# A change to a kernel

A Trainium2 kernel in raw Bass. Each change is traced through the code before it is run; then its result is given, and at the end why.

## The inputs

From the reference program:

~~~python
D_MODEL = 2048
BATCH = 1
SEQ = 256
DEPTH = 2
CHUNK = 64
Q_BLOCK = 128
N_MIXERS = 2
MLA_HEADS = 16
Q_LORA = 512
KV_LORA = 512
NOPE_DIM = 128
ROPE_DIM = 64
V_DIM = 128
ROPE_THETA = 10000.0
SB_HEADS = 16
SB_HEAD_DIM = D_MODEL // SB_HEADS
N_MEM = 256
MEM_HEADS = 4
MEM_HEAD_DIM = 128
D_FF = 5632
CONV_W = 3
EPS = 1e-6
N_A = (DEPTH + 1) // 2
N_B = DEPTH // 2
kernel_name = "hybrid_mla_stickbreaking_convffn_trunk"
_drawn_inputs = setup_inputs
def setup_inputs(seed: int = 0) -> dict:
    key = jax.random.key(seed)
    ks = jax.random.split(key, 24)
    f32 = jnp.float32
    def w(k, shape, fan_in):
        return jax.random.normal(k, shape, f32) * (fan_in ** -0.5)
    def gain(k, shape):
        return 1.0 + 0.01 * jax.random.normal(k, shape, f32)
    D = D_MODEL
    return {
        "x": jax.random.normal(ks[0], (BATCH, SEQ, D), f32),
        "mem": jax.random.normal(ks[1], (BATCH, N_MEM, D), f32),
        "positions": jnp.broadcast_to(jnp.arange(SEQ, dtype=jnp.int32), (BATCH, SEQ)),
        "norm_mix": gain(ks[2], (DEPTH, D)),
        "norm_mem_q": gain(ks[3], (DEPTH, D)),
        "norm_mem_kv": gain(ks[4], (DEPTH, D)),
        "norm_ffn": gain(ks[5], (DEPTH, D)),
        "norm_final": gain(ks[6], (D,)),
        "mla_w_down": w(ks[7], (N_A, D, Q_LORA + KV_LORA + ROPE_DIM), D),
        "mla_q_norm": gain(ks[8], (N_A, Q_LORA)),
        "mla_w_uq": w(ks[9], (N_A, Q_LORA, MLA_HEADS * (NOPE_DIM + ROPE_DIM)), Q_LORA),
        "mla_kv_norm": gain(ks[10], (N_A, KV_LORA)),
        "mla_w_ukv": w(ks[11], (N_A, KV_LORA, MLA_HEADS * (NOPE_DIM + V_DIM)), KV_LORA),
        "mla_w_o": w(ks[12], (N_A, MLA_HEADS * V_DIM, D), MLA_HEADS * V_DIM),
        "sb_w_qkv": w(ks[13], (N_B, D, 3 * SB_HEADS * SB_HEAD_DIM), D),
        "sb_w_o": w(ks[14], (N_B, SB_HEADS * SB_HEAD_DIM, D), SB_HEADS * SB_HEAD_DIM),
        "mem_w_q": w(ks[15], (DEPTH, D, MEM_HEADS * MEM_HEAD_DIM), D),
        "mem_w_kv": w(ks[16], (DEPTH, D, 2 * MEM_HEADS * MEM_HEAD_DIM), D),
        "mem_w_o": w(ks[17], (DEPTH, MEM_HEADS * MEM_HEAD_DIM, D), MEM_HEADS * MEM_HEAD_DIM),
        "ffn_w_in": w(ks[18], (DEPTH, D, 2 * D_FF), D),
        "ffn_conv_w": w(ks[19], (DEPTH, CONV_W, 2 * D_FF), CONV_W),
        "ffn_conv_b": 0.02 * jax.random.normal(ks[20], (DEPTH, 2 * D_FF), f32),
        "ffn_w_out": w(ks[21], (DEPTH, D_FF, D), D_FF),
    }
def setup_inputs(seed=0):
    import zlib
    import numpy as np
    out = dict(_drawn_inputs(seed))
    spreads = {}
    factors = {'norm_mix': 8.0,
     'norm_mem_q': 8.0,
     'norm_mem_kv': 8.0,
     'norm_ffn': 5.396,
     'norm_final': 5.573,
     'mla_q_norm': 8.0,
     'mla_kv_norm': 8.0,
     'ffn_conv_b': 2.817}
    for name, (base, spread) in spreads.items():
        noise = np.random.default_rng([zlib.crc32(name.encode()), seed]).standard_normal(out[name].shape)
        drawn = base * np.exp(spread * noise) if base else spread * noise
        out[name] = __import__('jax').numpy.asarray(drawn.astype(out[name].dtype))
    for name, factor in factors.items():
        out[name] = (out[name] * factor).astype(out[name].dtype)
    return out
~~~

## The kernel

This version passes the check below. Parts that the changes do not touch are left out, as marked.

~~~python
import math
from contextlib import ExitStack
import numpy as np
import concourse.bass as bass
from concourse import mybir
D_MODEL, TOK, DEPTH = 2048, 256, 2
HEADS, HEAD_DIM, ROPE = 16, 128, 64
LORA = 512
MEM_HEADS = 4
D_FF = 5632
EPS = 1e-6
THETA = 10000.0
CHUNK = 64
P = 128
KT = D_MODEL // P
LT = LORA // P
FT = D_FF // P
# ... lines 18 to 24 left out
NORMS = ["mix0", "memq0", "memkv0", "ffn0", "mix1", "memq1", "memkv1", "ffn1", "final"]
GAIN = {n: i * KT for i, n in enumerate(NORMS)}
GAIN["cq"] = len(NORMS) * KT
# ... lines 28 to 34 stand in the diff
LAST_WHOLE = 3
def two_sums(phase):
    return phase == "out1_3"
def stream_plan():
    plan, length, at, chunk_end = {}, {}, [0, 0, 0], []
    def phase(name, units, chunks, tiles):
        plan[name] = tuple(at)
        length[name] = units
        for _ in range(units):
            at[1] += chunks
            chunk_end.append(at[1])
        at[0] += units
        at[2] += 0 if in_one_part(name) else tiles
    for layer in range(DEPTH):
        if layer == 0:
            phase("cq", 8, 4, 4)
            phase("ckv", 8, 4, 4)
# ... lines 52 to 107 left out
def build(nc, stream, x_in, mem_in, pos_in, cols_in, mats_in, masks_in, out):
# ... lines 109 to 111 left out
    with ctx:
        def sb(name, shape, dt=f32):
            return ctx.enter_context(nc.sbuf_tensor(name, shape, dt))
        def sem(name):
            return ctx.enter_context(nc.semaphore(name))
# ... lines 117 to 142 left out
        rstd_q, rstd_kv = part(TOK + 2), part(TOK + 2)
# ... lines 144 to 150 left out
        norm_v, norm_t = sb_w[:, 0:TOK + 2], sb_sp[:, 0:TOK + 2]
# ... lines 152 to 162 left out
        cols = sb("cols", [P, N_COLS])
        mats = sb("mats", [P, 5, P])
        masks = sb("masks", [P, 4 * P + 2 * CHUNK], bf16)
        rstd_x = sb("rstd_x", [P, TOK + 2])
        rstd_m = sb("rstd_m", [P, TOK + 2])
# ... lines 168 to 175 left out
        banks = [ctx.enter_context(nc.psum_tensor(f"bank{i}", [P, 512], f32)) for i in range(8)]
# ... lines 177 to 194 left out
        stat_done = sem("stat_done")
        mean_ready = sem("mean_ready")
        log_ready, root_ready = sem("log_ready"), sem("root_ready")
# ... lines 198 to 234 left out
        NORM = {n: i for i, n in enumerate(
# ... lines 236 to 249 left out
        def half(g):
            return 4 if g % 2 else 0
        KEYS_AT = {("cq", 7): (0, 1), ("ckv", 0): (2, 3), ("ckv", 1): (4,), ("ckv", 2): (5,), ("ckv", 3): (6,), ("ckv", 4): (7,),
                   ("ckv", 5): (8, 9), ("ckv", 6): (10, 11), ("ckv", 7): (12,), ("memk0", 0): (13,), ("memk0", 1): (14,), ("memk0", 2): (15,)}
        MEMORY_STAT = [7, 3]
# ... lines 255 to 275 left out
        STICK_Z, STICK_OUT, STICK_STAT = 0, 2, 3
# ... lines 277 to 297 left out
        def _(pool):
# ... lines 299 to 303 left out
            def sum_squares(norm, n, count, tile):
                if n == 0:
                    if NORM[norm]:
                        pool.wait_ge(stat_done, NORM[norm])
# ... lines 308 to 328 left out
            def latent_square(name, n):
                pool.wait_ge(latent_ready, (name == "ckv") * LT + n + 1)
                sum_squares(name, n, LT, latent[:, (name == "ckv") * LT + n, :])
            def mem_square(k):
                pool.wait_ge(mem_squared, k + 1)
                nc.gpsimd.tensor_tensor(rstd_m[:, 0:TOK], rstd_m[:, 0:TOK], square_slot(None, k), ALU.add).then_inc(mem_summed, 1)
# ... lines 335 to 355 left out
            for n in range(LT):
                latent_square("ckv", n)
# ... lines 358 to 367 left out
            x_norm("mix1")
# ... lines 369 to 371 left out
            x_norm("final", KT - 4)
        @block.scalar
        def _(a):
# ... lines 375 to 382 left out
            def take_low(t, bank, chunk, at=HERE):
                a.wait_ge(chunks_done, at.chunk(chunk))
# ... lines 385 to 394 stand in the diff
                nc.scalar.activation(dst, src, ACT.Identity, scale=cols[:, gain:gain + 1], bias=0.0).then_inc(done, 1)
            def first_keys(phase, l):
                for k in KEYS_AT.get((phase, l), ()):
# ... lines 398 to 403 left out
                    nc.scalar.activation(square_slot(rstd_m[:, 0:TOK], k), mem_ring[:, k // 4 % 2, k % 4, :], ACT.Square).then_inc(mem_squared, 1)
            def first_hi(n):
                a.wait_ge(x_landed[x_lot(n)], 16)
                operand_hi(h[:, n, 0:TOK], x[:, n, :], GAIN["mix0"] + n)
# ... lines 408 to 410 left out
            def x_hi(norm, n):
                a.wait_ge(x_ready, X0[norm] + n + 1)
                if norm != "final":
                    operand_hi(h[:, n, 0:TOK], x[:, n, :], GAIN[norm] + n)
                else:
                    if n >= KT - 4:
                        nc.scalar.activation(last_squares(n), x[:, n, :], ACT.Square).then_inc(last_squared, 1)
                    nc.scalar.activation(gained[:, n, :], x[:, n, :], ACT.Identity,
                                         scale=cols[:, GAIN[norm] + n:GAIN[norm] + n + 1], bias=0.0).then_inc(final_gained, 1)
# ... lines 420 to 431 left out
            def exps(s, segs, scale, bank, at=HERE, to=probs, behind=0):
# ... lines 433 to 435 left out
                for i, (lo, hi) in enumerate(segs):
                    ins = nc.scalar.activation(to[:, lo:hi], banks[bank][:, lo:hi], ACT.Exp, scale=scale,
                                               bias=neg_top[:, i:i + 1], accum_out=total[:, i:i + 1])
                ins.then_inc(exp_done, 1)
            def copy_pt(s, width, bank, at=HERE, to=probs_t):
                a.wait_ge(pt_done, at.head(s + 1))
                nc.scalar.activation(to[:, 0:width], banks[bank][:, 0:width], ACT.Copy).then_inc(pt_copied, 1)
            def head_hi(o, dst, bank, at=HERE):
                a.wait_ge(pv_done, at.head(o + 1))
                nc.scalar.activation(dst, banks[bank][:, 0:TOK], ACT.Copy).then_inc(o_hi, 1)
# ... lines 446 to 449 left out
            a.dma_start(cols[:, 0:KT], cols_in[:, 0:KT]).then_inc(gain_landed, 16)
# ... lines 451 to 456 left out
            v0 = PLAN["cq"][0]
            for l in range(8):
                split(v0 + l + AHEAD)
                if l == 2:
                    a.dma_start(rope_a.bitcast(i32), pos_in).then_inc(pos_landed, 16)
                    a.dma_start(mats[:, :, :], mats_in).then_inc(consts_landed, 16)
                    a.dma_start(cols[:, KT:N_COLS], cols_in[:, KT:N_COLS]).then_inc(consts_landed, 16)
# ... lines 464 to 469 left out
                first_keys("cq", l)
            v0, _, t0 = PLAN["ckv"]
# ... lines 472 to 478 stand in the diff
                    operand_hi(act[:, HEADS + n, 0:TOK], latent[:, n, :], GAIN["cq"] + n)
                first_keys("ckv", l)
            def ckv_hi(n):
                a.wait_ge(latent_ready, LT + n + 1)
                operand_hi(act[:, HEADS + LT + n, 0:TOK], latent[:, LT + n, :], GAIN["ckv"] + n)
            for l in range(8):
                split(PLAN["memk0"][0] + l + AHEAD)
# ... lines 486 to 494 stand in the diff
                    a.wait_ge(angle_ready, 1)
                    nc.scalar.activation(sin, rope_a, ACT.Sin)
                    nc.scalar.activation(cos, rope_a, ACT.Sin, scale=0.5).then_inc(trig_ready, 1)
# ... lines 498 to 530 left out
            def stick_softplus(b, at):
                a.wait_ge(z_done, at.head(b + 1))
                nc.scalar.activation(sb_w, banks[STICK_Z][:, 0:384], ACT.Abs).then_inc(stick_act, 1)
                a.wait_ge(stick_act, at.product(4 * b + 1))
                nc.scalar.activation(sb_w, sb_w, ACT.Exp, scale=-1.0).then_inc(stick_act, 1)
                a.wait_ge(stick_act, at.product(4 * b + 2))
                nc.scalar.activation(sb_w, sb_w, ACT.Ln, bias=1.0).then_inc(stick_act, 1)
                a.wait_ge(stick_sp, at.head(b + 1))
                nc.scalar.activation(sp_hi, sb_sp, ACT.Copy).then_inc(sp_hi_ready, 1)
            def stick_weights(b, at):
                a.wait_ge(stick_sum, at.head(b + 1))
                a.wait_ge(pv_done, at.head(O0["mix1"] + b))
                nc.scalar.activation(sb_a, banks[STICK_Z][:, 0:384], ACT.Exp).then_inc(stick_act, 1)
            def stick_stage(p, at, side, attend):
                v0 = PLAN[f"sq{p}"][0]
                qb, kb = stick_banks(p % 2)
                b = 2 * (p - 1)
                for l in range(12):
# ... lines 549 to 555 stand in the diff
                        take_low(PLAN[f"sq{p}"][2] + j, qb + j, chunk_of(f"sq{p}", 6 if p == 0 else 3, j), at)
                    k_at = l - (8 if p else 9)
                    if k_at in (0, 1):
                        take_low(PLAN[f"sk{p}"][2] + k_at, kb + k_at, chunk_of(f"sk{p}", 3, k_at), at)
                    if attend:
# ... lines 561 to 564 left out
                        if l in (5, 10):
                            i = b + (l == 10)
                            head_hi(O0["mix1"] + i, head_dst(i, at), STICK_OUT, at)
                    if p == 1 and l < 8:
                        mem_hi(1, l)
            def stick_tail():
                b = HEADS - 2
                return {1: lambda: stick_softplus(b, HERE),
                        3: lambda: stick_weights(b, HERE),
                        4: lambda: (head_hi(O0["mix1"] + b, act[:, b, 0:TOK], STICK_OUT), stick_softplus(b + 1, HERE)),
                        6: lambda: stick_weights(b + 1, HERE),
                        7: lambda: head_hi(O0["mix1"] + b + 1, act[:, b + 1, 0:TOK], STICK_OUT)}
            def mem_hi(layer, k, again=False, done=op_hi):
                a.wait_ge(mem_landed[k // 4 % 2], 16 * mem_loads(layer, k, again))
                keys, values = kept_memory(layer, k)
                operand_hi((values if again else keys)[:, 0:TOK], mem_ring[:, k // 4 % 2, k % 4, :], GAIN[f"memkv{layer}"] + k, done)
# ... lines 581 to 588 left out
            def projections(layer, tail):
                norm = f"memq{layer}"
                for g in range(4):
                    phase = f"wo{layer}_{g}"
                    v0 = PLAN[phase][0]
                    side = residual_side(f"wo{layer}_{g - 1}", norm, g - 1, half(g - 1), EARLY) if g else None
                    for l in range(8):
                        split(v0 + l + AHEAD)
# ... lines 597 to 603 stand in the diff
                            side(l)
                        if layer == 0 and g == 1 and l >= 4:
                            mem_hi(layer, 2 * l, True, key_hi)
                            mem_hi(layer, 2 * l + 1, True, key_hi)
                v0 = PLAN[f"memq{layer}"][0]
# ... lines 609 to 614 left out
                        for k in again[2 * (l - 4):2 * (l - 4) + 2]:
                            mem_hi(layer, k, True)
                s0, o0 = SOFT0[f"mem{layer}"], O0[f"mem{layer}"]
# ... lines 618 to 624 stand in the diff
                    i = l - 2
                    if 0 <= i < MEM_HEADS:
                        exps(s0 + i, CROSS_SEGS, CROSS_SCALE, half(4) + i % 2, to=cross_probs[i % 2], behind=1)
# ... lines 628 to 632 left out
                for g in range(1, 4):
                    side = residual_side(f"memo{layer}_{g - 1}", f"ffn{layer}", g - 1, half(g), SHORT)
# ... lines 635 to 637 left out
            def ffn(layer):
                last_norm = "mix1" if layer == 0 else "final"
# ... lines 640 to 642 left out
                def conv_col(row, n, it):
                    base = c0 + row * FFN_TILES + n
                    if it is None:
                        return cols[:, base:base + 1]
                    return cols[:, bass.ds(it * (TWO * 4) + base, 1)]
                def tile_side(is_up, g, at, it):
# ... lines 649 to 651 left out
                    def linear(j):
                        n = first + j
                        a.wait_ge(u_ready, at.tile(n + 1))
                        nc.scalar.activation(conv[:, j % 2, :], u_ext[:, j % 2, 2:TOK + 2], ACT.Identity,
                                             scale=conv_col(2, 4 * g + j + is_up * FT, it),
                                             bias=conv_col(3, 4 * g + j + is_up * FT, it)).then_inc(conv_ready, 1)
                    def finish(j):
                        if is_up:
                            m = p0 + 4 * g + j
                            a.wait_ge(prod_ready, at.product(m + 1))
                            dst = act[:, 4 * g + j, 0:TOK] if it is None else \
                                act[:, bass.ds(it * (TWO * 4) + 4 * g + j, 1), 0:TOK].rearrange("p a n -> p (a n)")
                            nc.scalar.activation(dst, gates[:, j, :], ACT.Copy).then_inc(prod_hi, 1)
# ... lines 665 to 674 left out
                def stage(phase, n_units, side, at=HERE):
                    for l in range(n_units):
# ... lines 677 to 683 stand in the diff
                    for g in range(TWO):
                        stage(f"up{layer}_{g}", 8, tile_side(0, g, at, it), at)
# ... lines 686 to 707 left out
            ffn(0)
            stick_stage(0, HERE, residual_side("out0_3", "mix1", 3, half(4), EARLIER), False)
# ... lines 710 to 715 left out
            projections(1, {})
            ffn(1)
# ... lines 718 to 724 stand in the diff
                if v >= N_UNITS:
                    return
# ... lines 727 to 729 left out
            def take_sum(t, bank, at=HERE, to=None):
                to = tot[:, t % 2, :] if to is None else to
                dve.wait_ge(low_copied, at.tile(t + 1))
                nc.vector.tensor_tensor(to, low[:, t % 2, :], banks[bank][:, 0:TOK], ALU.add).then_inc(tile_summed, 1)
                dve.wait_ge(tile_summed, at.tile(t + 1))
                return to
            def whole(phase, unit, j, bank, at=HERE):
                dve.wait_ge(chunks_done, at.chunk(chunk_of(phase, unit, j)))
                return banks[bank][:, 0:TOK]
            def times_rstd(dst, src, rstd, scale=None):
                if scale is None:
                    return nc.vector.tensor_tensor(dst, src, rstd[:, 0:TOK], ALU.mult)
                return nc.vector.scalar_tensor_tensor(dst, src, scale, rstd[:, 0:TOK], ALU.mult, ALU.mult)
            def operand_lo(dst, src, gain, hi, op, hi_done=op_hi, done=op_lo):
                dve.wait_ge(hi_done, op + 1)
                nc.vector.scalar_tensor_tensor(dst, src, cols[:, gain:gain + 1], hi, ALU.mult, ALU.subtract).then_inc(done, 1)
            def first_keys(phase, l):
                for k in KEYS_AT.get((phase, l), ()):
                    dst = kept_memory(0, k)[0]
                    operand_lo(dst[:, TOK:2 * TOK], mem_ring[:, k // 4 % 2, k % 4, :], GAIN["memkv0"] + k, dst[:, 0:TOK], k, key_hi, key_lo)
            def x_lo(norm, n):
                if norm != "final":
                    operand_lo(h[:, n, TOK:2 * TOK], x[:, n, :], GAIN[norm] + n, h[:, n, 0:TOK], OP0[norm] + n)
# ... lines 753 to 759 stand in the diff
                dve.wait_ge(newton, 2 * i + 1)
                nc.vector.tensor_tensor(t, t, v, ALU.mult).then_inc(newton, 1)
                dve.wait_ge(newton, 2 * i + 2)
                nc.vector.scalar_tensor_tensor(dst, t, 1.5, dst, ALU.add, ALU.mult).then_inc(rstd_ready, 1)
                dve.wait_ge(rstd_ready, i + 1)
            def residual_side(phase, norm, g, bank0, places):
                t0 = PLAN[phase][2]
                def side(l, kinds="AB"):
                    for kind, j in places.get(l, ()):
# ... lines 769 to 771 left out
                        if kind == "A":
                            if in_one_part(phase):
                                total_tile = whole(phase, PLAN_UNITS[phase] - 1, j, bank0 + j)
                            elif two_sums(phase):
                                dve.wait_ge(first_added, j + 1)
                                dve.wait_ge(chunks_done, chunk_of(phase, PLAN_UNITS[phase] - LAST_WHOLE - 1, 3) + LAST_WHOLE * (j + 1))
                                total_tile = banks[half(g) + j][:, 0:TOK]
# ... lines 779 to 781 left out
                        elif norm != "final":
                            x_lo(norm, 4 * g + j)
                return side
            def store_v(dst, bank0, width, rstd, phase, unit, at=HERE):
# ... lines 786 to 789 left out
            def row_tops(s, segs, scale, bank, at=HERE):
# ... lines 791 to 795 left out
                nc.vector.tensor_scalar(neg_top, top, -scale, None, ALU.mult).then_inc(neg_top_ready, 1)
# ... lines 797 to 803 left out
            def head_lo(o, dst, hi, bank, at=HERE):
                dve.wait_ge(o_hi, at.head(o + 1))
                nc.vector.tensor_tensor(dst, banks[bank][:, 0:TOK], hi, ALU.subtract).then_inc(o_lo, 1)
# ... lines 807 to 835 left out
            def rotate(n, dsts, bank, at=HERE):
                dve.wait_ge(rot_done, at.pair(n + 1))
                nc.vector.tensor_tensor(rope_b, rope_a, cos, ALU.mult)
                nc.vector.tensor_tensor(q_rot, banks[bank][:, 0:TOK], sin, ALU.mult).then_inc(rope_mul, 1)
# ... lines 840 to 859 left out
            for l in range(8):
# ... lines 861 to 864 left out
                if 0 <= n < LT:
                    times_rstd(latent[:, n, :], whole("cq", 7, n, n), rstd_x).then_inc(latent_ready, 1)
# ... lines 867 to 873 left out
            for l in range(8):
                split(PLAN["memk0"][0] + l + AHEAD)
                if l < LT:
                    times_rstd(latent[:, LT + l, :], whole("ckv", 7, l, 4 + l), rstd_x).then_inc(latent_ready, 1)
# ... lines 878 to 894 left out
            def mla_stage(p, at, attend):
# ... lines 896 to 902 left out
                times_rstd(rope_a, whole(f"r{p}", 0, 0, 7, at), rstd_q).then_inc(rope_in, 1)
# ... lines 904 to 907 left out
                times_rstd(q_sb[:, e, 0, :], whole(f"q{p}", 0, 0, qb, at), rstd_q).then_inc(scaled, 1)
                if attend:
                    row_tops(s + 1, SEGS, SOFT, 4, at)
                times_rstd(q_sb[:, e, 1, :], whole(f"q{p}", 0, 1, qb + 1, at), rstd_q).then_inc(scaled, 1)
                rotate(p + 1 if p else 0, [(ALL, qr_sb[:, e, :])], 7, at)
                if p == 0:
                    times_rstd(rope_a, whole("krope", 1, 0, 4), rstd_x).then_inc(rope_in, 1)
# ... lines 915 to 920 left out
                for j in range(2):
                    times_rstd(k_sb[:, e, j, :], whole(f"k{p}", 0, j, kb + j, at), rstd_kv).then_inc(scaled, 1)
# ... lines 923 to 935 left out
            def stick_softplus(b, at):
                dve.wait_ge(stick_act, at.product(4 * b + 3))
                nc.vector.scalar_tensor_tensor(sb_sp, banks[STICK_Z][:, 0:384], 0.0, sb_w, ALU.max, ALU.add).then_inc(stick_sp, 1)
                dve.wait_ge(sp_hi_ready, at.head(b + 1))
                nc.vector.tensor_tensor(sp_lo, sb_sp, sp_hi, ALU.subtract).then_inc(sp_split, 1)
            def stick_stage(p, at, side, attend):
# ... lines 942 to 945 left out
                for l in range(12):
# ... lines 947 to 950 left out
                    for j in STICK_Q[p == 0].get(l, ()):
                        times_rstd(q_sb[:, e, j, :], take_sum(PLAN[f"sq{p}"][2] + j, qb + j, at), rstd_x, 1.0 / math.sqrt(HEAD_DIM)).then_inc(scaled, 1)
                    j = l - (8 if p else 9)
                    if j in (0, 1):
                        times_rstd(k_sb[:, e, j, :], take_sum(PLAN[f"sk{p}"][2] + j, kb + j, at), rstd_x).then_inc(scaled, 1)
# ... lines 956 to 971 left out
            def mem_lo(layer, k, again=False):
                keys, values = kept_memory(layer, k)
                dst = values if again else keys
# ... lines 975 to 987 left out
            def projections(layer, tail, ahead_of):
                norm = f"memq{layer}"
                for g in range(4):
                    side = residual_side(f"wo{layer}_{g - 1}", norm, g - 1, half(g - 1), EARLY) if g else None
                    for l in range(8):
# ... lines 993 to 997 left out
                        if layer == 1 and g == 0 and l < 4:
                            times_rstd(mem_k[:, l, :], take_sum(PLAN["memk1"][2] + l, half(1) + l), rstd_m).then_inc(scaled, 1)
# ... lines 1000 to 1005 left out
                        if layer == 0 and g == 1 and l >= 4:
                            mem_lo(layer, 2 * l, True)
                            mem_lo(layer, 2 * l + 1, True)
                            times_rstd(mem_k[:, l - 4, :], mem_k[:, l - 4, :], rstd_m).then_inc(scaled, 1)
# ... lines 1010 to 1018 left out
                for l in range(8):
# ... lines 1020 to 1025 left out
                    if l < 2:
                        for j in (2 * l, 2 * l + 1):
                            times_rstd(q_sb[:, j // 2, j % 2, :], whole(f"memq{layer}", 7, j, half(4) + j), rstd_x).then_inc(scaled, 1)
# ... lines 1029 to 1031 left out
                for t in range(2):
                    dve.wait_ge(chunks_done, chunk_of(f"memv{layer}", 7, t))
                    nc.vector.tensor_scalar(mem_v[:, t, :], banks[half(3) + t][:, :], rstd_m[:, TOK + t:TOK + t + 1], None, ALU.mult).then_inc(v_stored, 1)
# ... lines 1035 to 1045 left out
            def ffn(layer):
# ... lines 1047 to 1054 left out
                def tile_side(is_up, g, at, it):
# ... lines 1056 to 1078 left out
                    def take(j):
                        times_rstd(u_ext[:, j % 2, 2:TOK + 2], take_sum(t0 + j, half(1 + is_up) + j, at), rstd_x).then_inc(u_ready, 1)
# ... lines 1081 to 1138 left out
        def _(pe):
            mm = nc.tensor.matmul
            def unit(v, ks, width, bank_of, operand, first, last, free=None, at=HERE, parts=2, only=None):
                s = v % RING
                pe.wait_ge(lo_split, at.unit(v + 1))
                for j in range(width // P) if only is None else (only,):
                    if first and free:
                        free(j)
                    bank = banks[bank_of(j)]
# ... lines 1148 to 1160 left out
            def token_unit(v, ks, width, bank0, operand, first, last, free=None, at=HERE):
# ... lines 1162 to 1165 left out
                for t in range(2):
                    bank = banks[bank0 + t][:, 0:width]
                    for i, k in enumerate(ks):
# ... lines 1169 to 1171 left out
                        mm(bank, a_hi, wh, start=first and i == 0, stop=False)
                        mm(bank, a_hi, wl, start=False, stop=False)
                        ins = mm(bank, a_lo, wh, start=False, stop=last and i == len(ks) - 1)
# ... lines 1175 to 1179 left out
            def stat(norm, bank):
# ... lines 1181 to 1184 left out
                b, summed_squares = banks[bank], rstd_m if norm == "memkv0" else acc
                ins = mm(b[:, 0:TOK], ONES_MEAN, summed_squares[:, 0:TOK], start=True, stop=True)
                if norm in COLUMN_NORMS:
                    for t in range(2):
                        ins = mm(b[:, TOK + t:TOK + t + 1], summed_squares[:, t * P:(t + 1) * P], ONES_MEAN[:, 0:1], start=False, stop=True, skip_group_check=True)
                ins.then_inc(stat_done, 1)
            def summed(t, at=HERE):
                pe.wait_ge(tile_summed, at.tile(t + 1))
            def group(phase, ks_total, bank0, operand, free, ready=None, after=None, at=HERE, parts=2):
                v0 = PLAN[phase][0]
                n = ks_total // 2
                for l in range(n):
                    if ready:
                        ready(2 * l + 1)
                    unit(v0 + l, (2 * l, 2 * l + 1), 4 * P, lambda j: bank0 + j, operand, l == 0, l == n - 1, free, at, parts)
# ... lines 1200 to 1203 left out
            def mla_scores(s, e, i, at):
                b = banks[4]
# ... lines 1206 to 1213 left out
            def transpose_probs(s, blocks, bank, at=HERE, of=probs):
# ... lines 1215 to 1217 left out
                for src, dst in blocks:
                    ins = nc.tensor.transpose(banks[bank][:, dst:dst + P], of[:, src:src + P], IDENT)
                ins.then_inc(pt_done, 1)
            def weigh_values(o, bank, v_of, first, second, cols2, ready, at=HERE):
# ... lines 1222 to 1231 left out
            def rot(n, bank, at=HERE):
                pe.wait_ge(rope_in, at.pair(n + 1))
                mm(banks[bank][:, 0:TOK], ROT, rope_a, start=True, stop=True).then_inc(rot_done, 1)
            def mla_stage(p, at, attend):
# ... lines 1236 to 1245 left out
                if p == 0:
                    pe.wait_ge(op_lo, OP0["cq"] + LT)
# ... lines 1248 to 1267 left out
                if p == 0:
                    pe.wait_ge(op_lo, OP0["ckv"] + LT)
# ... lines 1270 to 1314 left out
            def stick_values(b, e, i, at):
                weigh_values(O0["mix1"] + b, STICK_OUT, lambda t: v_sb[:, e, t, i * P:(i + 1) * P], sb_a[:, 0:TOK], sb_a[:, TOK:TOK + P], P,
                             lambda: pe.wait_ge(stick_act, at.product(4 * b + 4)), at)
            def stick_stage(p, at, attend):
# ... lines 1319 to 1328 left out
                def free_k(j):
                    if p:
                        pe.wait_ge(v_stored, at.pair(V0["mix1"] + p))
                    else:
                        summed(out_t + 2 + j)
                def free_v():
                    if p:
                        summed(PLAN[f"sq{p}"][2] + 1, at)
                    else:
                        pe.wait_ge(mean_ready, NORM["mix1"] + 1)
                for l in range(12):
                    i = (0, 1, 2, 4, 5, 6, 3, 7, 8, 9, 10, 11)[l] if p == 0 else l
                    ks = tuple(range(4 * (i % 4), 4 * (i % 4) + 4))
                    first, last = i % 4 == 0, i % 4 == 3
                    if p == 0 and i < 4:
                        pe.wait_ge(op_lo, OP0["mix1"] + 4 * i + 4)
# ... lines 1345 to 1350 left out
                    if p == 0 and l == 5:
                        pe.wait_ge(x_ready, X0["mix1"] + KT)
                        stat("mix1", STICK_STAT)
                    if attend:
# ... lines 1355 to 1358 left out
                        if l in (4, 9):
                            if l == 4:
                                pe.wait_ge(v_stored, at.pair(V0["mix1"] + p))
                            stick_values(b + (l == 9), o, int(l == 9), at)
            def stick_tail():
                b = HEADS - 2
                def third():
                    pe.wait_ge(v_stored, V0["mix1"] + PAIRS)
# ... lines 1367 to 1370 left out
            def first_memory():
# ... lines 1372 to 1375 left out
                for l in range(8):
                    keys(PLAN["memk0"][0] + l, l)
                    if l == 1:
                        pe.wait_ge(latent_ready, LT + 1)
                        stat("cq", 4)
                    if l == 5:
                        pe.wait_ge(latent_ready, LT + 3)
                        stat("ckv", 6)
                for l in range(2):
                    unit(PLAN["krope"][0] + l, tuple(range(8 * l, 8 * l + 8)), P, lambda j: 4, from_h, l == 0, l == 1,
                         lambda j: pe.wait_ge(mean_ready, NORM["cq"] + 1), parts=1)
            def memory(layer, tail, free_low, v_count):
                v0 = PLAN[f"memk{layer}"][0]
                def free(j):
                    if j < 2:
                        free_low(j)
                    else:
                        pe.wait_ge(v_stored, v_count)
                for l in range(8):
                    pe.wait_ge(op_lo, OP0[f"memkv{layer}"] + 2 * l + 2)
# ... lines 1396 to 1398 left out
                stat(f"memkv{layer}", MEMORY_STAT[layer])
            def memo_taken(layer, g):
                return lambda j: pe.wait_ge(x_ready, X0[f"ffn{layer}"] + 4 * g + j + 1)
            def projections(layer, tail, taken):
                o_first = O0[f"mix{layer}"]
                for g in range(4):
                    t0 = PLAN[f"wo{layer}_{g}"][2]
                    def free(j, g=g, t0=t0):
                        if g == layer:
                            taken(j)
                        elif g == 1 - layer:
                            if j == 0:
                                pe.wait_ge(o_lo, o_first + HEADS)
                            if j == 3:
                                pe.wait_ge(mean_ready, NORM[f"memkv{layer}"] + 1)
                        else:
                            summed(t0 + j - 8)
                    def heads_ready(k):
                        pe.wait_ge(o_lo, o_first + k + 1)
                    def attend_last(l):
# ... lines 1419 to 1422 left out
                def query_stat(l):
                    if l == 7:
                        summed(t3 + 3)
                        stat(f"memq{layer}", half(3) + 3)
                group(f"memq{layer}", KT, half(4), from_h, lambda j: summed(t2 + j), norm_ready(f"memq{layer}"), query_stat, parts=1)
                s0, o0, sc = SOFT0[f"mem{layer}"], O0[f"mem{layer}"], SC0[f"memq{layer}"]
                values_stored = V0[f"mem{layer}"]
                def scores(i):
                    b = banks[half(4) + i % 2]
# ... lines 1432 to 1441 left out
                def values(i):
                    pe.wait_ge(pt_copied, s0 + i + 1)
                    b = banks[half(4) + VALUE_BANK[i]]
# ... lines 1445 to 1460 left out
                    values(i)
                def free_first(j):
                    if j == 0:
                        pe.wait_ge(v_stored, values_stored + 2)
                    elif j == 3:
                        pe.wait_ge(mean_ready, NORM[f"memq{layer}"] + 1)
                v0 = PLAN[f"memo{layer}_0"][0]
                pe.wait_ge(o_lo, o0 + 2)
                unit(v0, (0, 1), 4 * P, lambda j: half(5) + j, from_act, True, False, free_first, parts=1)
                pe.wait_ge(o_lo, o0 + MEM_HEADS)
                unit(v0 + 1, (2, 3), 4 * P, lambda j: half(5) + j, from_act, False, True, parts=1)
                for g in range(1, 4):
                    group(f"memo{layer}_{g}", MEM_HEADS, half(g + 1), from_act,
                          memo_taken(layer, g - 2) if g > 1 else None, parts=1)
            def ffn(layer):
# ... lines 1476 to 1478 left out
                def ffn_stat(l):
                    if l == 6:
                        memo_taken(layer, 3)(3)
                        stat(f"ffn{layer}", half(4) + 3)
                group(f"gate{layer}_0", KT, half(1), from_h, memo_taken(layer, 2), norm_ready(f"ffn{layer}"), ffn_stat)
                pe.wait_ge(mean_ready, NORM[f"ffn{layer}"] + 1)
                with pe.Fori(0, (GROUPS - 1) // TWO) as it:
                    at = At(it, units=TWO * 16, chunks=TWO * 64, tiles=TWO * 8, products=TWO * 4)
                    for g in range(TWO):
                        free_up, free_gate = free_of(f"up{layer}_{g}"), free_of(f"gate{layer}_{g + 1}")
                        group(f"up{layer}_{g}", KT, half(2), from_h, lambda j: free_up(j, at), at=at)
                        group(f"gate{layer}_{g + 1}", KT, half(1), from_h, lambda j: free_gate(j, at), at=at)
                group(f"up{layer}_{GROUPS - 1}", KT, half(2), from_h, free_of(f"up{layer}_{GROUPS - 1}"))
                for g in range(4):
                    phase = f"out{layer}_{g}"
                    ready = (lambda k: pe.wait_ge(prod_lo, layer * FT + k + 1)) if g == 0 else None
                    if two_sums(phase):
# ... lines 1496 to 1499 left out
                        for j in range(4):
                            for l in range(m, n):
                                unit(v0 + l, (2 * l, 2 * l + 1), 4 * P, lambda j: half(g) + j, from_act, l == m, l == n - 1,
                                     lambda j: summed(PLAN[f"out{layer}_{g - 1}"][2] + j), parts=1, only=j)
                            if j == 2:
                                pe.wait_ge(first_added, 4)
                                pe.wait_ge(squares_summed, SUMMED["final"] + 1)
                                mm(banks[half(4) + 3][:, 0:TOK], ONES_MEAN, acc[:, :], start=True, stop=False)
                        for i in range(4):
                            pe.wait_ge(last_squared, i + 1)
                            ins = mm(banks[half(4) + 3][:, 0:TOK], ONES_MEAN, last_squares(KT - 4 + i), start=False, stop=i == 3)
                        ins.then_inc(stat_done, 1)
                    else:
                        group(phase, FT, half(g + 1), from_act, free_of(phase), ready, parts=1 if in_one_part(phase) else 2)
# ... lines 1514 to 1517 left out
            def first_stat(l):
                if l == STAT_AT:
                    pe.wait_ge(consts_landed, 48)
                    pe.wait_ge(first_summed, KT - 1)
                    mm(banks[0][:, TOK:2 * TOK], ONES_MEAN, acc[:, :], start=False, stop=True, skip_group_check=True).then_inc(stat_done, 1)
# ... lines 1523 to 1552 left out
def weight_stream(w):
    units = []
    for layer in range(DEPTH):
        j = layer // 2
        if layer % 2 == 0:
# ... lines 1558 to 1565 left out
            for p in range(PAIRS):
                two = slice(2 * p, 2 * p + 2)
                r = units_of(uq[:, two, HEAD_DIM:].reshape(LORA, P), LT, 0, P)
                units.append(np.concatenate([r, r], 2))
                units.append(units_of(uq[:, two, :HEAD_DIM].reshape(LORA, 2 * P), LT, 0, 2 * P))
                units.append(units_of(ukv[:, two, 0].reshape(LORA, 2 * P), LT, 0, 2 * P))
                units.append(units_of(ukv[:, two, 1].reshape(LORA, 2 * P), LT, 0, 2 * P))
            w_o = w["mla_w_o"][j]
        else:
            for p in range(PAIRS):
                q, k, v = (units_of(w["sb_w_qkv"][j], 4, i * D_MODEL + p * 2 * P, 2 * P) for i in range(3))
                units += [q[:3], k[:3], q[3:], k[3:], v] if p == 0 else [q, k, v]
            w_o = w["sb_w_o"][j]
        if layer:
            units.append(units_of(w["mem_w_kv"][layer], 2, 0, 4 * P))
        units += [units_of(w_o, 2, g * 4 * P, 4 * P) for g in range(4)]
        units.append(units_of(w["mem_w_q"][layer], 2, 0, 4 * P))
        units.append(units_of(w["mem_w_kv"][layer], 2, 4 * P, 4 * P))
        units += [units_of(w["mem_w_o"][layer], 2, g * 4 * P, 4 * P) for g in range(4)]
        for g in range(GROUPS):
            units.append(units_of(w["ffn_w_in"][layer], 2, g * 4 * P, 4 * P))
            units.append(units_of(w["ffn_w_in"][layer], 2, D_FF + g * 4 * P, 4 * P))
        units += [units_of(w["ffn_w_out"][layer], 2, g * 4 * P, 4 * P) for g in range(4)]
    return np.concatenate(units)
def feature_columns(w):
    rows = []
    for layer in range(DEPTH):
        rows += [w["norm_mix"][layer], w["norm_mem_q"][layer], w["norm_mem_kv"][layer], w["norm_ffn"][layer]]
    rows += [w["norm_final"], w["mla_q_norm"][0], w["mla_kv_norm"][0]]
    for layer in range(DEPTH):
# ... lines 1596 to 1601 stand in the diff
    for i in range(P):
        half = i % ROPE < ROPE // 2
        rot[i + ROPE // 2 if half else i - ROPE // 2, i] = -1.0 if half else 1.0
    tri = -np.tril(np.ones((P, P), np.float32))
    return np.stack([np.eye(P, dtype=np.float32), np.full((P, P), 1.0 / D_MODEL, np.float32), tri,
                     np.full((P, P), -1.0, np.float32), rot], 1)
def constant_masks(bf16):
    rows = np.zeros((P, P), np.float32)
    rows[0, :CHUNK] = 1.0
    cols = np.zeros((P, CHUNK), np.float32)
    cols[0] = BIG
    keys, queries = np.mgrid[0:P, 0:P]
    strict = np.where(keys < queries, 0.0, BIG).astype(np.float32)
    return np.concatenate([rows, np.eye(P, dtype=np.float32), strict, strict, cols, cols], 1).astype(bf16)
def kernel(**inputs):
    import concourse.bacc as bacc
    from concourse.bass_utils import run_bass_kernel_spmd
    w = {k: np.asarray(v) for k, v in inputs.items()}
    bf16 = mybir.dt.np(mybir.dt.bfloat16)
    arrays = {
        "stream": weight_stream(w),
        "x_in": np.ascontiguousarray(w["x"][0].T.reshape(KT, P, TOK)),
        "mem_in": np.ascontiguousarray(w["mem"][0].T.reshape(KT, P, TOK)),
        "pos_in": np.ascontiguousarray(np.broadcast_to(w["positions"].astype(np.int32), (P, TOK))),
# ... lines 1626 to 1636 left out
~~~

## The check

Each version is built for the chip and then run in the instruction-level simulator with its race detector on. The run must end, and the outputs must be finite and agree with the reference within bounds. A version can fail by a data race, a semaphore race, a deadlock, NaN or inf, wrong values, a read of memory that it has not written, or a refusal by the build. The simulator fills memory that was never written with NaN and refuses most reads of bytes that still belong to an earlier tile.

## Change 1, to the kernel above

~~~diff
--- before.py
+++ after.py
@@ -28,7 +28,8 @@
 GAIN["ckv"] = GAIN["cq"] + LT
 CONV = GAIN["ckv"] + LT
 INV_FREQ = CONV + DEPTH * 4 * 2 * FT
-N_COLS = INV_FREQ + 1
+EPS_COL = INV_FREQ + 1
+N_COLS = EPS_COL + 1
 def in_one_part(phase):
     return phase[:4] not in ("memk", "gate") and phase[:2] not in ("wo", "up", "sq", "sk") and \
         (phase[:3] != "out" or phase == "out0_3")
@@ -385,10 +386,11 @@
                 if t >= 2:
                     a.wait_ge(tile_summed, at.tile(t - 1))
                 nc.scalar.activation(low[:, t % 2, :], banks[bank][:, TOK:2 * TOK], ACT.Copy).then_inc(low_copied, 1)
-            def root(norm, dst):
-                a.wait_ge(mean_ready, NORM[norm] + 1)
+            def root(norm, dst, bank, ratio=1.0, col=0):
+                a.wait_ge(stat_done, NORM[norm] + 1)
                 w = norm_width(norm)
-                nc.scalar.activation(norm_t[:, 0:w], norm_v[:, 0:w], ACT.Ln).then_inc(log_ready, 1)
+                nc.scalar.activation(norm_t[:, 0:w], banks[bank][:, col:col + w], ACT.Ln, scale=ratio,
+                                     bias=cols[:, EPS_COL:EPS_COL + 1]).then_inc(log_ready, 1)
                 a.wait_ge(log_ready, NORM[norm] + 1)
                 nc.scalar.activation(dst[:, 0:w], norm_t[:, 0:w], ACT.Exp, scale=-0.5).then_inc(root_ready, 1)
             def operand_hi(dst, src, gain, done=op_hi):
@@ -472,7 +474,7 @@
             for l in range(8):
                 split(v0 + l + AHEAD)
                 if l == STAT_AT:
-                    root("mix0", rstd_x[:, :])
+                    root("mix0", rstd_x[:, :], 0, col=TOK)
                 n = l - STAT_AT - 1
                 if 0 <= n < LT:
                     a.wait_ge(latent_ready, n + 1)
@@ -486,9 +488,9 @@
                 if 0 < l <= LT:
                     ckv_hi(l - 1)
                 if l == 2:
-                    root("cq", rstd_q)
+                    root("cq", rstd_q, 4, D_MODEL / LORA)
                 if l == 6:
-                    root("ckv", rstd_kv)
+                    root("ckv", rstd_kv, 6, D_MODEL / LORA)
                 first_keys("memk0", l)
                 if l == 5:
                     a.preload_act_table_set("trig_and_small")
@@ -549,7 +551,7 @@
                     split(v0 + l + AHEAD, at)
                     side(l)
                     if p == 0 and l == 6:
-                        root("mix1", rstd_x[:, :])
+                        root("mix1", rstd_x[:, :], STICK_STAT)
                     if p == 0 and l == 6:
                         nc.scalar.activation(exact[:, 768:768 + 2 * P], mats[:, 2:4, :].rearrange("p i n -> p (i n)"), ACT.Copy).then_inc(sums_ready, 1)
                     for j in STICK_Q[p == 0].get(l, ()):
@@ -597,7 +599,7 @@
                         if g == 0 and l in tail:
                             tail[l]()
                         if g == 0 and l == KEYS_SCALED[layer]:
-                            root(f"memkv{layer}", rstd_m[:, :])
+                            root(f"memkv{layer}", rstd_m[:, :], MEMORY_STAT[layer])
                         if layer and g == 0 and l < 4:
                             take_low(PLAN[f"memk{layer}"][2] + l, half(1) + l, chunk_of(f"memk{layer}", 7, l))
                         if side:
@@ -618,7 +620,7 @@
                 for l in range(8):
                     split(PLAN[f"memv{layer}"][0] + l + AHEAD)
                     if l == 0:
-                        root(norm, rstd_x[:, :])
+                        root(norm, rstd_x[:, :], half(3) + 3)
                     i = l - 4
                     if 0 <= i < MEM_HEADS - 1:
                         copy_pt(s0 + i, 2 * TOK, half(4) + 2, to=cross_probs_t[i])
@@ -677,7 +679,7 @@
                         split(PLAN[phase][0] + l + AHEAD, at)
                         side(l)
                 stage(f"gate{layer}_0", 8, residual_side(f"memo{layer}_3", f"ffn{layer}", 3, half(4), EARLY))
-                root(f"ffn{layer}", rstd_x[:, :])
+                root(f"ffn{layer}", rstd_x[:, :], half(4) + 3)
                 a.preload_act_table_set("silu_and_others")
                 with a.Fori(0, (GROUPS - 1) // TWO) as it:
                     at = At(it, units=TWO * 16, chunks=TWO * 64, tiles=TWO * 8, products=TWO * 4)
@@ -718,7 +720,7 @@
             side = residual_side("out1_3", "final", 3, half(4), EARLY)
             for l in range(4):
                 side(l)
-            root("final", rstd_x[:, :])
+            root("final", rstd_x[:, :], half(4) + 3)
         @block.vector
         def _(dve):
             def split(v, at=HERE):
@@ -753,7 +755,7 @@
             def find_rstd(norm, dst, bank, ratio=1.0, col=0):
                 i, w = NORM[norm], norm_width(norm)
                 v, t, dst = norm_v[:, 0:w], norm_t[:, 0:w], dst[:, 0:w]
-                dve.wait_ge(stat_done, i + 1)
+                dve.wait_ge(log_ready, i + 1)
                 nc.vector.tensor_scalar(v, banks[bank][:, col:col + w], ratio, EPS, ALU.mult, ALU.add).then_inc(mean_ready, 1)
                 dve.wait_ge(root_ready, i + 1)
                 nc.vector.scalar_tensor_tensor(t, dst, -0.5, dst, ALU.mult, ALU.mult).then_inc(newton, 1)
@@ -1596,6 +1598,7 @@
         rows += [w["ffn_conv_w"][layer, i] for i in range(3)] + [w["ffn_conv_b"][layer]]
     inv_freq = THETA ** (-np.arange(0, ROPE, 2, dtype=np.float32) / np.float32(ROPE))
     rows.append(np.tile(inv_freq.astype(np.float32), 4))
+    rows.append(np.full(P, EPS, np.float32))
     return np.ascontiguousarray(np.concatenate(rows).reshape(-1, P).T)
 def constant_matrices():
     rot = np.zeros((P, P), np.float32)
~~~

### Trace

1. Hunks in order.
   - `EPS_COL` takes index INV_FREQ+1 and `N_COLS` grows by one column.
   - `root` gains `bank, ratio, col`. It waits `stat_done` instead of `mean_ready`. Its Ln reads PSUM with `scale=ratio` and a bias from `cols`, and still writes `norm_t`.
   - The call sites pass bank 0 col TOK (mix0), 4 (cq), 6 (ckv), `STICK_STAT`=3 (mix1), `MEMORY_STAT` 7/3 (memkv), half(3)+3=7 (memq) and half(4)+3=3 (ffn, final).
   - `find_rstd` on VectorE waits `log_ready` instead of `stat_done`.
   - `feature_columns` appends a row of P copies of EPS.

2. Column index. GAIN["cq"]=9*16=144, ckv=148, CONV=152, INV_FREQ=152+2*4*88=856, EPS_COL=857, N_COLS=858. The rows array has 152 gain columns, 704 convolution columns, then `np.tile(inv_freq, 4)` = 32*4 = 128 elements, one column at 856. The new row is column 857. Name and data agree. SBUF grows by 4 bytes per partition, so a space sum is skipped.

3. Who writes `cols[:, 857]` before its first read? The DMA `cols[:, KT:N_COLS]` increments `consts_landed` by 16. ScalarE's first reader is `root("mix0")`, and no printed ScalarE wait on `consts_landed` stands before it. The stat for mix0 on TensorE runs after `pe.wait_ge(consts_landed, 48)`, and its matmul increments `stat_done`. Two of the increments are printed here (mats, cols); the third is in left-out lines, and 48 matches three full DMAs. `root` waits `stat_done >= 1`, so the column has landed.

4. Operand legality. Input is fp32 PSUM, output fp32 SBUF, scale is an immediate 1.0 or 4.0, bias a [128,1] SBUF operand. ACTIVATE computes func(scale*in+bias), so Ln sees 4*m+EPS, the same number as VectorE's `v`. Values agree, up to rounding that the Newton step then refines. Ln followed by Exp is the earlier pair.

5. Could ScalarE and VectorE read one bank together? The Trainium skill's PSUM page says even two reads on one bank and quadrant collide. For norm i, ScalarE reads after `stat_done` i+1 and VectorE's `tensor_scalar` waits `log_ready` i+1, incremented by that very Ln. Other VectorE reads of the same bank:
   - mix0, bank 0: latent tile 0 is `whole("cq",7,0,0)`, also bank 0, but it multiplies by `rstd_x`, so it is issued after `find_rstd`.
   - cq, bank 4: stat waits `latent_ready` LT+1, so ckv tile 0 has left bank 4; later tiles use 5, 6, 7.
   - ckv, bank 6: stat waits LT+3, so tile 2 is drained; tile 3 is bank 7.
   - memq, bank 7: stat follows `summed(t3 + 3)`; memv uses banks 4 and 5.
   - ffn, bank 3: stat follows `memo_taken(layer, 3)(3)`.
   - final, bank 3: follows `first_added` 4, and the remaining sums come from banks 4 to 7.
   - mix1, bank 3: stat follows `x_ready` for all KT tiles.

   None overlaps.

6. Could TensorE overwrite the bank while ScalarE reads? Most of its printed waits before reuse are on `mean_ready` (krope, free_v, j==3 in projections, free_first, the ffn loop). `mean_ready` now follows `log_ready`, so both reads are over. For final, the bank is not reused in the printed lines.

7. Deadlock: `mean_ready` now needs ScalarE to reach `root`. Does ScalarE wait before that on TensorE work behind the same `mean_ready`?
   - ffn: root follows splits up to gate0+7+AHEAD. With AHEAD below RING these need units no later than gate0+6 or so, and TensorE waits only after gate0's eight units.
   - memkv0: TensorE waits at the first unit of wo0_1; root sits within wo0_0's loop.
   - memkv1: wo1_0 goes to banks 0-3, and j==3 of its very first unit waits `mean_ready`. Root is at g==0, l==KEYS_SCALED[1], a left-out constant. VectorE multiplies mem_k by `rstd_m` from l=0, which points to 0. Then only `split(v0+AHEAD)` precedes, needing unit v0+AHEAD-RING, below v0 for AHEAD under RING. A larger constant could block, but VectorE's use at l=0 argues against one.
   - mix1: ScalarE roots at l==6, TensorE waits for bank 3 at the v units from l=8.
   - cq: root at l==2; TensorE waits after eight memk0 units.
   - memq: root at memv l==0, TensorE waits at memo_0.

   No cycle appears in printed lines.

8. The lost wait. `mean_ready` also ordered ScalarE after all earlier VectorE work. Ln writes `norm_t` (= `sb_sp[:, 0:TOK+2]`) and Exp writes dst. Is any VectorE reader still open?
   - Between cq and ckv: the Newton steps of cq use `norm_t`. The ckv stat needs all four ckv latents summed, the last issued by VectorE at l=3. If `find_rstd` for cq is at l==2, mirroring ScalarE, its final wait on `rstd_ready` precedes latent l=3. The call is in lines 878 to 894, left out; placed after l=3's latent, the ckv stat alone would not close it.
   - memkv1: the last `sb_sp` reader on VectorE is sp_lo of head 15, which increments `sp_split`. ScalarE has already passed `stick_weights(b + 1)`, waiting `stick_sum`, whose sums consume the split parts. Closed as far as printed.
   - memq, ffn, mix1, final: each stat needs squares of x added by VectorE after the earlier find_rstd; ordered.
   - dst: `rstd_x` readers precede those adds in VectorE order. `rstd_m` holding the memory squares is read by the stat matmul itself, which `stat_done` closes.

9. `norm_v` aliases `sb_w`, which ScalarE also writes. Only VectorE touches `norm_v` now, after `log_ready`, behind ScalarE's earlier `sb_w` writes. The next ScalarE writer of `sb_w` waits `z_done`, which needs scaled queries after `find_rstd`. Closed.

10. Semaphores. `log_ready` has one incrementer, once per norm, and thresholds i+1 in NORM order. `stat_done` gains a waiter only. No ambiguous wait.

11. Weighing. The value path, operand rules, bank exclusivity and bank release all close. The riskiest new access is the ScalarE read of the statistic's bank beside VectorE, closed by `dve.wait_ge(log_ready, i + 1)`. What remains open is `norm_t` between cq and ckv, plus aliases of the scratch parts in left-out lines. The forecast is that it passes, with a data race as the likeliest alternative.

Verdict before the run: it passes the check (chance of passing: 83 in 100).

### Result

The version passed the check. It also gave the right result on a Trainium2 chip.

## Why change 1 passed

A near version failed with a data race:

~~~text
PsumBankConflict: PSUM bank conflict (core 0): Activation READ(bank0) and the earlier DVE READ(bank0) both use PSUM bank 0, partitions 0-31, and nothing orders them: the earlier instruction is DVE instruction #35 and engine Activation is only synchronized with DVE instructions through #27.
[cut]
~~~

From that version to this one (the hunks that bear on the fault; 5 others are left out):

~~~diff
--- before.py
+++ after.py
@@ -756,5 +756,5 @@
                 i, w = NORM[norm], norm_width(norm)
                 v, t, dst = norm_v[:, 0:w], norm_t[:, 0:w], dst[:, 0:w]
-                dve.wait_ge(stat_done, i + 1)
+                dve.wait_ge(log_ready, i + 1)
                 nc.vector.tensor_scalar(v, banks[bank][:, col:col + w], ratio, EPS, ALU.mult, ALU.add).then_inc(mean_ready, 1)
                 dve.wait_ge(root_ready, i + 1)
@@ -1191,7 +1191,4 @@
                         ins = mm(b[:, TOK + t:TOK + t + 1], summed_squares[:, t * P:(t + 1) * P], ONES_MEAN[:, 0:1], start=False, stop=True, skip_group_check=True)
                 ins.then_inc(stat_done, 1)
-            def stat_taken(norm):
-                pe.wait_ge(mean_ready, NORM[norm] + 1)
-                pe.wait_ge(log_ready, NORM[norm] + 1)
             def summed(t, at=HERE):
                 pe.wait_ge(tile_summed, at.tile(t + 1))
~~~

The change makes ScalarE's Ln read `banks[bank]` directly, while VectorE's `tensor_scalar` in `find_rstd` reads the same bank and columns. The PSUM skill page counts two engines reading one bank and quadrant at once as a collision. `dve.wait_ge(log_ready, i + 1)` keeps them apart, because only that Ln increments `log_ready`.

In the near version both engines waited on `stat_done`, so either read could come first. The message reports Activation READ(bank0) against the earlier DVE READ(bank0), DVE instruction #35, with Activation synchronized with DVE only through #27. It does not print the source lines. The pair is likely the mix0 statistic, the one that `root("mix0", rstd_x[:, :], 0, col=TOK)` puts in bank 0.

The new wait also makes `mean_ready` follow Ln, since `tensor_scalar` increments it after that wait. The near version's `stat_taken` made TensorE wait on both `mean_ready` and `log_ready`. In this version a wait on `mean_ready` alone shows both reads finished before the bank is rewritten. That TensorE part follows from the code; the near run does not test it.

The bias column is also ready: TensorE waits `consts_landed` 48 before the mix0 statistic, and ScalarE waits for that statistic.

The trace in hindsight. The forecast was right. Step 5 decided it, by tracing the Ln and `tensor_scalar` through `log_ready`; step 6 added the release through `mean_ready`. One detail is false: step 10 says that `stat_done` gains a waiter only, but the diff also takes VectorE's wait in `find_rstd` off it, so ScalarE's wait replaces VectorE's; this does not change the forecast. Step 5's list of banks also passes over memkv0 and memkv1, in banks 7 and 3. Step 7 rested on the left-out sizes of AHEAD, RING and `KEYS_SCALED`, and its claim that VectorE's use at l=0 points to an early root is a guess. Step 8 left open where VectorE finds the cq rstd, and its memkv1 part assumed where the left-out tail runs. The pass settles for the simulator that no deadlock occurs and that `norm_t` is not raced between cq and ckv; the correct chip run is one observation and proves no ordering.

To carry over. When a change gives a second engine its own read of a PSUM bank, check that one read waits on the other's completion, and that the semaphore which releases the bank follows both.
